# A change to a kernel

A Trainium2 kernel in raw Bass. Each change is traced through the code before it is run; then its result is given, and at the end why.

## The inputs

From the reference program:

~~~python
D_MODEL = 1024
BATCH = 1
SEQ = 128
DEPTH = 1
DEC_BATCH = 1
DEC_SEQ = 1024
PAST_LEN = 256
GRID_W = 64
A_HEADS = 4
A_HEAD_DIM = 64
A_WIDTH = A_HEADS * A_HEAD_DIM
CHUNK = 128
POOL_WINDOWS = (2, 4, 8, 16)
POOL_GROUP = 64
B_WIDTH = len(POOL_WINDOWS) * POOL_GROUP
C_HEADS = 8
QK_NOPE = 64
QK_ROPE = 32
V_DIM = 64
Q_LORA = 384
KV_LORA = 256
C_WIDTH = C_HEADS * V_DIM
MIX_WIDTH = A_WIDTH + B_WIDTH + C_WIDTH
ROPE_AXIS = QK_ROPE // 2
ROPE_THETA = 10000.0
Q_BLOCK = 128
ATTN_SCALE = (QK_NOPE + QK_ROPE) ** -0.5
OFF_U = 0
OFF_V = OFF_U + A_WIDTH
OFF_P = OFF_V + A_WIDTH
OFF_CQ = OFF_P + B_WIDTH
OFF_CKV = OFF_CQ + Q_LORA
OFF_KR = OFF_CKV + KV_LORA
PROJ_COLS = OFF_KR + QK_ROPE
N_EXPERTS = 16
EXPERT_FF = 1024
EC_CAPACITY = 2
NORM_EPS = 1e-6
kernel_name = "hybrid_diffusion_ec_mla_step"
_drawn_inputs = setup_inputs
def setup_inputs(seed: int = 0) -> dict:
    key = jax.random.key(seed)
    ks = jax.random.split(key, 26)
    f32 = jnp.float32
    def nrm(k, shape, scale):
        return jax.random.normal(k, shape, f32) * scale
    return {
        "x_prompt": nrm(ks[0], (BATCH, SEQ, D_MODEL), 1.0),
        "x_sample": nrm(ks[1], (DEC_BATCH, DEC_SEQ, D_MODEL), 1.0),
        "cache_ckv": nrm(ks[2], (DEC_BATCH, DEPTH, PAST_LEN, KV_LORA), 1.0),
        "cache_krope": nrm(ks[3], (DEC_BATCH, DEPTH, PAST_LEN, QK_ROPE), 1.0),
        "c": nrm(ks[4], (DEC_BATCH, D_MODEL), 1.0),
        "c_ctx": nrm(ks[5], (D_MODEL,), 1.0),
        "w_ada": nrm(ks[6], (DEPTH, D_MODEL, 6 * D_MODEL), 0.5 * D_MODEL ** -0.5),
        "b_ada": nrm(ks[7], (DEPTH, 6 * D_MODEL), 0.01),
        "norm1_g": 1.0 + nrm(ks[8], (DEPTH, D_MODEL), 0.05),
        "norm2_g": 1.0 + nrm(ks[9], (DEPTH, D_MODEL), 0.05),
        "w_in": nrm(ks[10], (DEPTH, D_MODEL, PROJ_COLS), D_MODEL ** -0.5),
        "w_s": nrm(ks[11], (DEPTH, A_HEADS, CHUNK, CHUNK), CHUNK ** -0.5),
        "b_s": 1.0 + nrm(ks[12], (DEPTH, A_HEADS, CHUNK), 0.1),
        "w_pool": nrm(ks[13], (DEPTH, len(POOL_WINDOWS), POOL_GROUP, POOL_GROUP), POOL_GROUP ** -0.5),
        "pool_scale": 1.0 + nrm(ks[14], (DEPTH, B_WIDTH), 0.1),
        "q_norm_g": 1.0 + nrm(ks[15], (DEPTH, Q_LORA), 0.05),
        "w_qb": nrm(ks[16], (DEPTH, Q_LORA, C_HEADS * (QK_NOPE + QK_ROPE)), Q_LORA ** -0.5),
        "kv_norm_g": 1.0 + nrm(ks[17], (DEPTH, KV_LORA), 0.05),
        "w_kvb": nrm(ks[18], (DEPTH, KV_LORA, C_HEADS * (QK_NOPE + V_DIM)), KV_LORA ** -0.5),
        "w_out": nrm(ks[19], (DEPTH, MIX_WIDTH, D_MODEL), MIX_WIDTH ** -0.5),
        "w_router": nrm(ks[20], (DEPTH, D_MODEL, N_EXPERTS), D_MODEL ** -0.5),
        "w_e1": nrm(ks[21], (DEPTH, N_EXPERTS, D_MODEL, EXPERT_FF), D_MODEL ** -0.5),
        "w_e3": nrm(ks[22], (DEPTH, N_EXPERTS, D_MODEL, EXPERT_FF), D_MODEL ** -0.5),
        "w_e2": nrm(ks[23], (DEPTH, N_EXPERTS, EXPERT_FF, D_MODEL), EXPERT_FF ** -0.5),
        "final_norm_g": 1.0 + nrm(ks[24], (D_MODEL,), 0.05),
    }
def setup_inputs(seed=0):
    import zlib
    import numpy as np
    out = dict(_drawn_inputs(seed))
    spreads = {}
    factors = {'cache_ckv': 8.0,
     'cache_krope': 8.0,
     'b_ada': 4.416,
     'norm2_g': 5.258,
     'b_s': 4.629,
     'pool_scale': 4.017,
     'q_norm_g': 8.0}
    for name, (base, spread) in spreads.items():
        noise = np.random.default_rng([zlib.crc32(name.encode()), seed]).standard_normal(out[name].shape)
        drawn = base * np.exp(spread * noise) if base else spread * noise
        out[name] = __import__('jax').numpy.asarray(drawn.astype(out[name].dtype))
    for name, factor in factors.items():
        out[name] = (out[name] * factor).astype(out[name].dtype)
    return out
~~~

## The kernel

This version passes the check below. Parts that the changes do not touch are left out, as marked.

~~~python
from contextlib import ExitStack
import numpy as np
import concourse.bass as bass
from concourse import mybir
ALU = mybir.AluOpType
ACT = mybir.ActivationFunctionType
F32 = mybir.dt.float32
U32 = mybir.dt.uint32
AX_X = mybir.AxisListType.X
P = 128
D = 1024
KD = D // P
NS, NPR = 1024, 128
T = NS + NPR
NT = T // P
GROUPS = [(0, 512), (512, 512), (1024, 128)]
GTILES = [range(0, 4), range(4, 8), range(8, 9)]
PAST = 256
KEYS = NS + PAST
# ... lines 20 to 25 left out
NE = 16
CAPS, CAPP = 2 * NS // NE, 2 * NPR // NE
CAP = CAPS + CAPP
PSLOTS = NE * CAPP
YPT = 5120
# ... lines 31 to 33 left out
FLAT_AT = [PAD, PAD + 512, NS + 3 * PAD]
RING = 6
LAST = NT - 1
HALVED = NT - 2
R_TILES = (range(0, 4), range(4, 5), range(5, 6), range(6, 7), range(7, 8), range(8, 9))
PROMPT_GROUP = 5
QUICK = 2
PICKED = T + 1124
# ... lines 42 to 47 left out
        for n, at in ((NS, FLAT_AT[0]), (NPR, FLAT_AT[2])):
# ... lines 49 to 95 left out
def build(nc, x_prompt, x_sample, cache_ckv, cache_krope, c, c_ctx, w_ada, b_ada, norm1_g, norm2_g,
# ... lines 97 to 103 left out
    with ctx:
# ... lines 105 to 108 left out
        ps = ctx.enter_context(nc.psum_tensor("ps", [P, 8, 512], F32))
        bank = [ps[:, b, :] for b in range(8)]
# ... lines 111 to 154 left out
        x2n_p = view(hreg, 8192, D)
        y_rows = [view(hreg, s * D, D) for s in range(2)]
        x2_p = view(hreg, 2048, D)
        pick_p = view(hreg, 3072, PSLOTS)
        pick_gate = view(hreg, 3328, PSLOTS)
        pick_gate_T = view(hreg, 3584, 2, P)
        diag_idx = view(hreg, 3840, PSLOTS)
# ... lines 162 to 164 left out
        diag_gate = view(hreg, 7168, PSLOTS)
# ... lines 166 to 171 left out
        xpT = view(hreg, YPT, KD, PSLOTS)
# ... lines 173 to 181 left out
        aff_p = view(creg, 768, P)
# ... lines 183 to 193 left out
        top_val = view(creg, T + 836, CAP)
# ... lines 195 to 197 left out
        flip_sb = view(creg, PICKED + 96, 3 * P + 1 + NS // P)
        earlier = flip_sb[:, P + 1:2 * P + 1]
# ... lines 200 to 202 left out
        ident, ones = const[:, 0:P], const[:, P:2 * P]
# ... lines 204 to 206 left out
        modT = sb("modT", [P, 2, 48])
        gain1 = sb("gain1", [P, 2, KD])
        gain2 = sb("gain2", [P, 2, KD])
# ... lines 210 to 222 left out
        list_idx = sb("list_idx", [48, CAP], U32)
# ... lines 224 to 272 left out
        rows_mm, rows_out, back_mm, aff_out = (sem(s) for s in ("rows_mm", "rows_out", "back_mm", "aff_out"))
# ... lines 274 to 277 left out
        diag_ok, row_mm, onehot_ok, xp_mm, xp_ok, turn_mm, pgt_ok = (sem(s) for s in (
            "diag_ok", "row_mm", "onehot_ok", "xp_mm", "xp_ok", "turn_mm", "pgt_ok"))
        gated_ok = sem("gated_ok")
# ... lines 281 to 441 left out
        def _(pe):
# ... lines 443 to 459 left out
            for n, job in enumerate(JOBS):
# ... lines 461 to 541 left out
                elif kind == "pool":
# ... lines 543 to 545 left out
                    gn, at = GROUPS[g][1], FLAT_AT[g]
# ... lines 547 to 591 left out
            def score(i, n, ch):
                t, j = divmod(n, 2)
                if n == 0:
                    pe.wait_ge(k_out, i * 3 + ch + 1)
                if n == 1 and ch == 0:
                    pe.wait_ge(q_out, i * 6 + 6)
                if n >= 2 and ch == 0:
                    pe.wait_ge(exp_ok, i * 18 + n - 1)
                if t < NT - 1:
                    k0, kn = ((0, 512), (512, 512), (1024, 256))[ch]
                else:
                    k0, kn = KEYS, NPR
                mm = pe.matmul(bank[3 * (n % 2) + ch][:, 0:kn], qT[:, j, t * P:(t + 1) * P], kT[:, j, k0:k0 + kn],
                               start=True, stop=True)
                if ch == 2 or t == NT - 1:
                    mm.then_inc(s_mm, 1)
# ... lines 608 to 623 left out
            def attend(i, fill):
                def bank_free(user):
                    at = MID_ORDER.index(user)
                    if at < 2:
                        pe.wait_ge(v_out, i * 3 + 2 + at)
                    elif MID_ORDER[at - 2][0] == "turn":
                        turn_out(pe, i, *MID_ORDER[at - 2][1:])
                    else:
                        pe.wait_ge(pv_out, i * NT + MID_ORDER[at - 2][1] + 1)
# ... lines 633 to 641 left out
                def weigh(t):
# ... lines 643 to 646 left out
                    for kt in range(10) if t < NT - 1 else range(10, 11):
                        if kt == 8:
                            turn_out(pe, i, 2 * t + 1, 2)
                        for j in range(2):
                            src = kt if t < NT - 1 else 0
                            mm = pe.matmul(pv_at(t)[64 * j:64 * j + 64, :], v_sb[:, kt, 64 * j:64 * j + 64],
                                           probT[:, 2 * (t % 2) + j, src * P:(src + 1) * P],
# ... lines 654 to 662 stand in the diff
                    turn(n - 2, 1)
                    turn(n - 2, 2)
# ... lines 665 to 672 stand in the diff
                score(i, 17, 0)
                fill(1)
                turn(14, 2)
# ... lines 676 to 686 left out
            def out_proj(x, ks=range(KD)):
                t, hf = divmod(x, 2)
                if ks[0] == 0:
                    if x == 0:
                        pe.wait_ge(w_out_in, 16)
                        evicted(pe, NUM[("pool", 1, 2)])
                    if hf == 0:
                        pe.wait_ge(pv_out, 3 * NT + t + 1)
                    if x >= 6:
                        pe.wait_ge(o_out, x - 1)
                    elif x >= 4:
                        pe.wait_ge(o_out, x - 3)
                for k in ks:
                    mm = pe.matmul(bank[o_bank(x)], mixT[:, k, t * P:(t + 1) * P],
                                   w_out_sb[:, k, hf * 512:(hf + 1) * 512], start=(k == 0), stop=(k == KD - 1))
                if ks[-1] == KD - 1:
                    mm.then_inc(o_mm, 1)
# ... lines 704 to 710 left out
            def h2_turn(t, hf):
                if t < HALVED:
                    pe.wait_ge(x2_ok, t + 1)
                else:
                    pe.wait_ge(x2_late, 2 * (t - HALVED) + hf + 1)
# ... lines 716 to 752 left out
            def shift_spread():
                pe.wait_ge(add_out, 1)
                for cnd in range(2):
                    mm = pe.matmul(bank[7][:, 288 + cnd * NE:288 + (cnd + 1) * NE],
                                   ident[0:2, cnd:cnd + 1].to_broadcast([2, P]), shift_rows[0:2, :], start=True, stop=True)
                mm.then_inc(add_mm, 1)
            def spread_rows(g):
                pe.wait_ge(prob_ok, g + 1)
                at = R_TILES[g][0]
# ... lines 762 to 768 stand in the diff
                                          prob_e[:, t, e:e + 1].to_broadcast([P, P]), ident)
# ... lines 770 to 776 stand in the diff
            def prompt_by_expert():
                pe.wait_ge(prob_ok, PROMPT_GROUP + 1)
                pe.wait_ge(ranked, 1)
# ... lines 780 to 799 stand in the diff
                for t in range(NS // P):
                    if t % 4 == 0:
                        pe.wait_ge(slots_ok, 2 * e + t // 4 + 1)
                    mm = pe.matmul(bank[QUICK_BANK[e]][:, 0:2], onehot[:, t, :], prob_e[:, t, e:NE + 1:NE - e],
                                   start=(t == 0), stop=(t == NS // P - 1))
                mm.then_inc(quick_mm, 1)
            out_proj(4)
# ... lines 807 to 812 left out
            out_proj(5, range(4, 6))
            by_token(0)
            out_proj(5, range(6, KD))
            h2_turn(1, 0)
            h2_turn(1, 1)
            out_proj(6, range(0, 4))
            logits(1)
            out_proj(6, range(4, KD))
# ... lines 821 to 839 stand in the diff
            h2_turn(7, 1)
            spread_rows(3)
            out_proj(16, range(3, 4))
            logits(7)
# ... lines 844 to 852 stand in the diff
            out_proj(17, range(7, KD))
            quick_list(0)
# ... lines 855 to 857 left out
            prompt_by_expert()
            prompt_rows()
# ... lines 860 to 865 stand in the diff
                pe.transpose(o[:, 0:CAPS], x_rows[b][:, k * P:(k + 1) * P], ident).then_inc(tr_mm, 1)
            def back(e, k, q):
                if k == 0:
                    pe.wait_ge(y_out, e * 8 + 8)
                pe.wait_ge(tr_out, q - 1)
# ... lines 871 to 878 stand in the diff
                pe.wait_ge(y_out, 8)
                for a, x in enumerate((list_val, list_idx_f)):
                    mm = pe.transpose(bank[4][:, a * NE:(a + 1) * NE], x[0:NE, :], ident[0:NE, 0:NE])
                mm.then_inc(flip_mm, 1)
            def flipped_lists():
                pe.wait_ge(turned_ok, 1)
                for a in range(2):
                    mm = pe.matmul(bank[5][32:32 + NE, a * P:(a + 1) * P], list_turned[:, a * NE:(a + 1) * NE],
                                   flip_sb[:, 0:P], start=True, stop=True)
                mm.then_inc(flip_mm, 1)
            def merged_lists():
# ... lines 890 to 893 left out
            def expert(half, b, first=False, final=False, lists=()):
                e = half * 2 + b
                pe.wait_ge(xp_put, e + 1)
                for f in range(8):
                    s = f // 4
                    if f % 4 == 0:
                        pe.wait_ge(w1_in[s], e * 16 + 16)
                        pe.wait_ge(w3_in[s], e * 16 + 16)
                    for w, o, freed in ((w1, bank[f % 2], silu_ok), (w3, bank[2 + f % 2], hid_ok)):
                        if not (first and f < 2):
                            pe.wait_ge(freed, e * 8 + f - 1)
                        for k in range(KD):
                            if f == 0 and w is w1 and k in (0, KD - 1):
                                pe.wait_ge(tr_out, e * 16 + (8 if first else 0) - (k == 0))
                            mm = pe.matmul(o[:, 0:CAP], w[s][:, k, (f % 4) * P:(f % 4 + 1) * P], xsT[b][:, k, :],
                                           start=(k == 0), stop=(k == KD - 1))
# ... lines 910 to 928 stand in the diff
                        if dm == 0 and f % 4 == 0:
                            pe.wait_ge(w2_in[f // 4], e * 16 + 16)
                        if dm == 0 and f in (0, 7):
                            pe.wait_ge(hid_ok, e * 8 + 7 + f // 7)
                        mm = pe.matmul(bank[4 + dm % 2][:, 0:CAP], w2[f // 4][:, f % 4, dm * P:(dm + 1) * P],
                                       hidT[:, f, :], start=(f == 0), stop=(f == 7))
                    mm.then_inc(y_mm, 1)
            pe.wait_ge(lg_out, NT)
# ... lines 937 to 943 stand in the diff
            expert(0, 1, lists=(half_lists, flipped_lists, merged_lists))
            expert(1, 0)
            with pe.Fori(1, NE // 2 - 1) as i2:
                expert(i2, 1)
                expert(i2 + 1, 0)
            expert(NE // 2 - 1, 1, final=True)
            for n in range(KD):
                back(NE - 1, n, NE * 16 - 8 + n)
                half = n // 4
                for k in (2 * n - 8 * half, 2 * n - 8 * half + 1):
                    mm = pe.transpose(bank[2 * half + k // 4][:, k % 4 * P:(k % 4 + 1) * P],
                                      ypT[:, k, half * P:(half + 1) * P], ident)
                if k == KD - 1:
                    mm.then_inc(yp_mm, 1)
            for half in range(2):
                pe.wait_ge(yp_out, half + 1)
# ... lines 960 to 964 left out
        def _(act):
# ... lines 966 to 978 left out
            for n, job in enumerate(JOBS):
                kind = job[0]
                o = bank[n % 8]
                if kind in ("ckv", "cq"):
                    g0, gn = GROUPS[job[2]]
                    src = ckvT if kind == "ckv" else cqT
                    at = g0 if job[2] < 2 or kind == "cq" else KEYS
# ... lines 986 to 992 left out
                    act.activation(sq[:, squares % 4, 0:gn], src[:, job[1], at:at + gn], ACT.Square).then_inc(sq_ok, 1)
# ... lines 994 to 1007 left out
                elif kind == "va":
                    if job[1] == 0:
                        act.wait_ge(gain_ok, 1)
                        evicted(act, NUM[("h", 2, KD - 1)])
                        for g, (x, w) in enumerate(GROUPS):
                            for k in range(1, KD, 2):
                                a = act.activation(hT[:, k, x:x + w], hT[:, k, x:x + w], ACT.Identity,
                                                   bias=modT[:, g // 2, k:k + 1], scale=gain1[:, g // 2, k:k + 1])
# ... lines 1016 to 1021 left out
                elif kind == "pool":
                    g0, gn = GROUPS[job[2]]
                    a = act.activation(mixT[:, 2 + job[1], g0:g0 + gn], o[:, 0:gn], ACT.Copy,
                                       scale=vT[:, V_PS + job[1]:V_PS + job[1] + 1])
# ... lines 1026 to 1084 left out
            def rows_evict(g):
                a, z = R_TILES[g][0] * P, (R_TILES[g][-1] + 1) * P
                for e in range(QUICK) if g < 4 else (1,):
                    act.wait_ge(rows_mm, 2 * g + e + 1)
                    act.activation(rank_rows[:, e, a:z], bank[ROWS_BANK[e]][:, 0:z - a], ACT.Copy).then_inc(rows_out, 1)
# ... lines 1090 to 1097 left out
            def x2_scale(p):
                act.wait_ge(rec2_ok, p + 1)
                act.activation(x2n_of(p), x2_of(p), ACT.Copy, scale=rs_x[:, p:p + 1]).then_inc(x2n_ok, 1)
            def half_square(t, hf):
                if hf == 0:
                    if t < LAST:
                        act.wait_ge(xn_st[t % 2], 16 * (t // 2))
                    else:
                        act.wait_ge(var2_ok, HALVED + 1)
                act.wait_ge(x2_late, 2 * (t - HALVED) + hf + 1)
                cols = slice(hf * 512, hf * 512 + 512)
# ... lines 1109 to 1128 left out
            act.activation(stat[0:1, 27:28], ones[0:1, 0:1], ACT.Exp)
# ... lines 1130 to 1132 left out
            act.activation(stat[32:33, 27:28], ones[32:33, 0:1], ACT.Sqrt)
            half_square(8, 0)
            h2_evict(8, 0)
            half_square(8, 1)
            h2_evict(8, 1)
            x2_root(8)
# ... lines 1139 to 1149 stand in the diff
                    act.wait_ge(rows_landed[n], 32)
                elif n == LATE:
                    act.wait_ge(tr_out, NE * 16)
# ... lines 1153 to 1156 left out
                act.activation(fin_squares[n % 2], rows, ACT.Square, accum_out=ss).then_inc(fss_ok, 1)
# ... lines 1158 to 1161 left out
            def expert(e, first=False, final=False):
                for f in range(8):
                    act.wait_ge(h_mm, e * 16 + 2 * f + 1)
# ... lines 1165 to 1173 stand in the diff
                    act.activation(yT[:, dm, :], bank[4 + dm % 2][:, 0:CAPS], ACT.Copy,
                                   scale=modT[:, 0, 40 + dm:41 + dm])
                    act.activation(hreg[:, bass.ds(e * CAPP + YPT + dm * PSLOTS, CAPP)],
                                   bank[4 + dm % 2][:, CAPS:CAP], ACT.Copy,
                                   scale=modT[:, 1, 40 + dm:41 + dm]).then_inc(y_out, 1)
                    if final:
                        if dm > 0:
                            fin_sqrt(dm - 1)
                        fin_square(dm)
            expert(0, first=True)
# ... lines 1184 to 1187 left out
            for half in range(2):
                act.wait_ge(yp_mm, half + 1)
# ... lines 1190 to 1197 left out
        def _(dve):
            steps = [0]
            def then(ins):
                steps[0] += 1
                ins.then_inc(dve_step, 1)
# ... lines 1203 to 1207 left out
            def fold_wq(i, ks=range(3)):
                dve.wait_ge(wq_in, i * 16 + 16)
                for k in ks:
# ... lines 1211 to 1215 left out
                    for s in range(2):
                        ins = dve.tensor_scalar(dst[:, :, :, s, :], src[:, :, :, 1 - s, :], g, None, ALU.mult)
                if ks[-1] == 2:
                    ins.then_inc(wq_ok, 1)
            normed = 0
            for n, job in enumerate(JOBS):
# ... lines 1222 to 1228 left out
                elif kind == "w_s":
                    dve.tensor_copy(wsT[:].rearrange("p h q -> p (h q)"), o).then_inc(out_d, 1)
                    dve.wait_ge(ssx_ok, 3)
                    dve.tensor_scalar(rs_x, ss_x, 1.0 / D, EPS, ALU.mult, ALU.add).then_inc(var_ok, 1)
# ... lines 1233 to 1235 left out
                    for t in range(NT):
                        dve.tensor_scalar(x_sb[:, t, :], x_sb[:, t, :], rx[:, t:t + 1], None,
                                          ALU.mult).then_inc(xn_ok, 1)
# ... lines 1239 to 1243 left out
                elif kind == "mod":
                    r = job[1]
                    v = o.rearrange("p (j g c) -> p g j c", j=4, g=4)
                    for cnd in range(2):
                        ins = dve.tensor_copy(modT[:, cnd, 16 * r:16 * r + 16].rearrange("p (g j) -> p g j", g=4),
                                              v[:, :, :, cnd])
                    ins.then_inc(out_d, 1)
                    if r in (0, 2):
                        evicted(dve, n)
                        gain, at, vn = (gain1, 8, V_N1) if r == 0 else (gain2, 32, V_N2)
                        for cnd in range(2):
                            ins = dve.scalar_tensor_tensor(out=gain[:, cnd, :], in0=modT[:, cnd, at:at + 8], scalar=1.0,
                                                           in1=vT[:, vn:vn + 8], op0=ALU.add, op1=ALU.mult)
                        ins.then_inc(gain_ok, 1)
                    if r == 0:
                        dve.wait_ge(gain_ok, 1)
                        evicted(dve, NUM[("h", 2, KD - 2)])
                        for g, (x, w) in enumerate(GROUPS):
                            for k in range(0, KD, 2):
                                ins = dve.tensor_scalar(hT[:, k, x:x + w], hT[:, k, x:x + w],
                                                        gain1[:, g // 2, k:k + 1], modT[:, g // 2, k:k + 1],
                                                        ALU.mult, ALU.add)
                            ins.then_inc(mod_h_d, 1)
# ... lines 1267 to 1272 left out
                elif kind == "pin":
                    m, g = job[1], job[2]
                    gn = GROUPS[g][1]
                    if (m, g) == (0, 0):
# ... lines 1277 to 1280 left out
                        for s in range(2):
                            ins = dve.tensor_copy(dst[:, :, :, s, :], src[:, :, :, 1 - s, :])
                        ins.then_inc(wrot_ok, 1)
                    dve.tensor_copy(pin[:, m, FLAT_AT[g]:FLAT_AT[g] + gn], o[:, 0:gn]).then_inc(out_d, 1)
                elif kind == "ckv":
                    g0, gn = GROUPS[job[2]]
                    at = g0 if job[2] < 2 else KEYS
                    dve.tensor_copy(ckvT[:, job[1], at:at + gn], o[:, 0:gn]).then_inc(out_d, 1)
# ... lines 1289 to 1291 left out
                elif kind in ("sskv", "ssq"):
# ... lines 1293 to 1297 left out
                    dve.tensor_scalar(r, o[:, 0:gn], 1.0 / width, EPS, ALU.mult, ALU.add).then_inc(nvar_ok, 1)
# ... lines 1299 to 1302 left out
                    if kind == "sskv":
                        at = g0 if g < 2 else KEYS
                        for m in range(2):
                            ins = dve.scalar_tensor_tensor(out=ckvT[:, m, at:at + gn], in0=ckvT[:, m, at:at + gn],
                                                           scalar=vT[:, V_KN + m:V_KN + m + 1], in1=r,
                                                           op0=ALU.mult, op1=ALU.mult)
                        ins.then_inc(out_d, 1)
                    else:
                        dve.wait_ge(rope_in, 32)
                        dve.tensor_tensor(q_mul[:, g0:g0 + gn], q_mul[:, g0:g0 + gn], r, ALU.mult).then_inc(out_d, 1)
                elif kind == "kr":
                    g0, gn = GROUPS[job[1]]
                    at = g0 if job[1] < 2 else KEYS
# ... lines 1316 to 1323 left out
                    dve.tensor_tensor(kT[64:128, 1, at:at + gn], tmp, main, ALU.add).then_inc(out_d, 1)
                elif kind == "gate":
# ... lines 1326 to 1336 left out
                    dve.tensor_tensor(mixT[:, m, g0:g0 + gn], mixT[:, m, g0:g0 + gn], tmp, ALU.mult).then_inc(out_d, 1)
# ... lines 1338 to 1411 left out
            def routing_tables():
# ... lines 1413 to 1415 left out
                for cnd in range(2):
                    ins = dve.tensor_tensor(w_rs[:, cnd, :, :], w_r[:], gain2[:, cnd, :].unsqueeze(2).to_broadcast([P, KD, 32]),
# ... lines 1418 to 1424 left out
            def o_evict(x):
# ... lines 1426 to 1431 left out
                dve.tensor_tensor(x2_of(t)[:, hf * 512:(hf + 1) * 512], bank[o_bank(x)],
                                  g1_rows[:, t // LAST, hf * 512:(hf + 1) * 512], ALU.mult).then_inc(o_out, 1)
# ... lines 1434 to 1440 left out
            def half_add(t, hf):
# ... lines 1442 to 1447 left out
                cols = slice(hf * 512, hf * 512 + 512)
                dve.tensor_tensor(x2_of(t)[:, cols], x2_of(t)[:, cols], again_of(t)[:, cols], ALU.add).then_inc(x2_late, 1)
            def mean2(p):
                dve.wait_ge(ss2_ok, p + 1)
                dve.tensor_scalar(rs_x[:, p:p + 1], ss_x[:, p:p + 1], 1.0 / D, EPS, ALU.mult, ALU.add).then_inc(var2_ok, 1)
            def half_mean(t):
                dve.wait_ge(ss_half, 2 * (t - HALVED) + 2)
                routed(dve.tensor_tensor(ss_x[:, t:t + 1], ss2[:, 0:1], ss2[:, 1:2], ALU.add))
                dve.tensor_scalar(rs_x[:, t:t + 1], ss_x[:, t:t + 1], 1.0 / D, EPS, ALU.mult,
                                  ALU.add).then_inc(var2_ok, 1)
            def norm2(p):
                dve.wait_ge(sqrt2_ok, p + 1)
                dve.reciprocal(rs_x[:, p:p + 1], rs_x[:, p:p + 1]).then_inc(rec2_ok, 1)
# ... lines 1461 to 1463 left out
            def by_token(t):
                dve.wait_ge(tok_mm, t + 1)
                dve.wait_ge(rec2_ok, t + 1)
                dve.scalar_tensor_tensor(out=logit[:, t, :], in0=bank[7][:, t * NE:(t + 1) * NE], scalar=rs_x[:, t:t + 1],
                                         in1=shift_add[:, t // LAST, :], op0=ALU.mult, op1=ALU.add).then_inc(tok_out, 1)
            done = [0]
            def routed(ins):
                done[0] += 1
                ins.then_inc(r_step, 1)
                dve.wait_ge(r_step, done[0])
# ... lines 1474 to 1480 left out
            def normalised(g):
                a, z = R_TILES[g][0], R_TILES[g][-1] + 1
                dve.wait_ge(r_exp, g + 1)
                routed(dve.tensor_reduce(r_stat[:, 1, a:z], prob_e[:, a:z, 0:NE], AX_X, ALU.add))
                routed(dve.reciprocal(r_stat[:, 2, a:z], r_stat[:, 1, a:z]))
                dve.tensor_tensor(prob_e[:, a:z, 0:NE], prob_e[:, a:z, 0:NE],
                                  r_stat[:, 2, a:z].unsqueeze(2).to_broadcast([P, z - a, NE]),
                                  ALU.mult).then_inc(prob_ok, 1)
# ... lines 1489 to 1508 left out
            def counted(e, g):
                a, z = R_TILES[g][0], R_TILES[g][-1] + 1
                own = rank_rows[:, e, a * P:z * P]
                if (e, g) == (0, 4):
                    dve.wait_ge(rows_mm, 9)
                    own = bank[ROWS_BANK[0]][:, 0:P]
                else:
                    dve.wait_ge(rows_out, 2 * g + e + (g < 4))
                for t in range(a):
                    above(e, t, own, ALU.is_gt, a - 1)
                for t in R_TILES[g]:
                    at = (t - a) * P
                    if t:
                        above(e, t, rank_rows[:, e, 0:t * P], ALU.is_ge, 1)
                    above(e, t, own[:, at:], ALU.is_gt, 0)
                    ties(e, t, own[:, at:at + P])
# ... lines 1525 to 1528 left out
            def slots(e):
                n = NS // P // 2
                for half in range(2):
                    tiles = slice(half * n, half * n + n)
                    dve.tensor_tensor(onehot[:, tiles, :], slot_row.unsqueeze(1).to_broadcast([P, n, P]),
                                      rank[:, e, tiles].unsqueeze(2).to_broadcast([P, n, P]),
                                      ALU.is_equal).then_inc(slots_ok, 1)
# ... lines 1536 to 1541 left out
            def probs_out(half):
                r = 32 * half
                dve.wait_ge(back_mm, half + 1)
                dve.tensor_copy(aff[r:r + NE, :], bank[ROWS_BANK[1]][0:NE, :]).then_inc(aff_out, 1)
            def pick(vals, idx, rows, n, last):
                for r in n:
                    v = vals[:, 8 * r:8 * r + 8]
                    routed(dve.max(v, rows))
                    ins = dve.max_index(idx[:, 8 * r:8 * r + 8], v, rows)
                    if r < last:
                        ins = dve.match_replace(rows, v, rows, -1.0)
# ... lines 1553 to 1560 stand in the diff
                                            src[0:NE, CAPS:CAP].unsqueeze(1).to_broadcast([NE, NE, CAPP]),
# ... lines 1562 to 1576 stand in the diff
            logits_out(0)
            mean2(1)
            norm2(1)
# ... lines 1580 to 1583 left out
            norm2(2)
            o_evict(6)
            by_token(1)
            logits_out(2)
            by_token(2)
            o_evict(7)
# ... lines 1590 to 1614 stand in the diff
            by_token(7)
            shifted(4)
            normalised(4)
            o_evict(16)
            half_add(8, 0)
            counted(0, 4)
# ... lines 1621 to 1634 left out
            def gathered(b, k, q):
                dve.wait_ge(tr_mm, q + 1)
                dve.tensor_scalar(xsT[b][:, k, 0:CAPS], bank[6 + k % 2][:, 0:CAPS], gain2[:, 0, k:k + 1],
                                  modT[:, 0, 24 + k:25 + k], ALU.mult, ALU.add).then_inc(tr_out, 1)
            def back(e, b, k, q, first=False, last=False):
# ... lines 1640 to 1643 left out
                if last:
                    if k == 0:
                        dve.wait_ge(late_in, 16)
                    dve.scalar_tensor_tensor(out=y_rows[b][:, k * P:(k + 1) * P], in0=o[:, 0:P],
                                             scalar=picked[:, e:e + 1], in1=y_rows[1 - b][:, k * P:(k + 1) * P],
                                             op0=ALU.mult, op1=ALU.add).then_inc(tr_out, 1)
                    return
                dve.tensor_scalar(y_rows[b][:, k * P:(k + 1) * P], o[:, 0:P],
                                  creg[:, bass.ds(PICKED + e, 1)], None, ALU.mult).then_inc(tr_out, 1)
            def expert(e, b, unscattered=False, final=False, lists=()):
                for f in range(8):
                    dve.wait_ge(silu_ok, e * 8 + f + 1)
                    dve.wait_ge(h_mm, e * 16 + 2 * f + 2)
                    dve.tensor_tensor(hidT[:, f, :], bank[2 + f % 2][:, 0:CAP], silu_h[:, f % 2, :],
# ... lines 1658 to 1665 stand in the diff
            def hidden(e, f):
                dve.wait_ge(silu_ok, e * 8 + f + 1)
                dve.wait_ge(h_mm, e * 16 + 2 * f + 2)
                dve.tensor_tensor(hidT[:, f, :], bank[2 + f % 2][:, 0:CAP], silu_h[:, f % 2, :],
                                  ALU.mult).then_inc(hid_ok, 1)
            def sample_picks(rounds):
                pick(list_val[0:48, :], list_idx[0:48, :], aff[0:48, :], rounds, CAPS // 8 - 1)
            def half_lists():
                routed(dve.tensor_copy(list_idx_f[0:48, :], list_idx[0:48, 0:CAPS]))
                dve.tensor_scalar(list_idx_f[32:48, :], list_idx_f[32:48, :], float(NS // 2), None,
                                  ALU.add).then_inc(list_ok, 1)
            def turned_lists():
                dve.wait_ge(flip_mm, 1)
                dve.tensor_copy(list_turned, bank[4][:, 0:2 * NE]).then_inc(turned_ok, 1)
            def merged_lists():
# ... lines 1681 to 1686 left out
                dve.tensor_tensor(top_val[last, 0:CAPS], first_v, last_v, ALU.max)
                routed(dve.tensor_tensor(diff, first_i, last_i, ALU.subtract))
                routed(dve.tensor_tensor(diff, diff, mask, ALU.mult))
                dve.tensor_tensor(top_idx_f[last, 0:CAPS], diff, last_i, ALU.add).then_inc(merged, 1)
            def picks_out():
                dve.wait_ge(picks_mm, 1)
                dve.tensor_copy(picked[:, QUICK:NE], bank[4][:, QUICK:NE])
# ... lines 1694 to 1700 stand in the diff
                hidden(0, f)
                if f == 2:
                    ranks(1)
# ... lines 1704 to 1719 stand in the diff
                expert(i2 * 2 + 2, 0)
            expert(NE - 1, 1, final=True)
            def fin_var(n):
                _, ss, rs = fin_sets[n]
                dve.wait_ge(fss_ok, n + 1)
                dve.tensor_scalar(rs, ss, 1.0 / D, EPS, ALU.mult, ALU.add).then_inc(fvar_ok, 1)
            def fin_scale(n):
                rows, ss, rs = fin_sets[n]
# ... lines 1728 to 1730 left out
                dve.scalar_tensor_tensor(out=rows, in0=rows, scalar=ss, in1=final_row,
                                         op0=ALU.mult, op1=ALU.mult).then_inc(fin_ok, 1)
# ... lines 1733 to 1750 left out
        def _(pool):
            steps = [0]
            def then(ins):
                steps[0] += 1
                ins.then_inc(pool_step, 1)
# ... lines 1756 to 1775 left out
            for t in range(HALVED):
                pool.wait_ge(o_out, 2 * t + 2)
                pool.wait_ge(xa_in[t % 2], 16 * (t // 2 + 1))
                rows = x2_of(t)
                pool.tensor_tensor(rows, rows, x_again[t % 2], ALU.add).then_inc(x2_ok, 1)
# ... lines 1781 to 1789 left out
            def put_prompt(e):
                pool.tensor_copy(xsT[e % 2][:, :, CAPS:CAP], xpT[:, :, e * CAPP:(e + 1) * CAPP]).then_inc(xp_put, 1)
# ... lines 1792 to 1805 left out
            pool.wait_ge(xp_ok, 1)
# ... lines 1807 to 1832 left out
ACT_TURNS = [(n, ch) for n in range(18) for ch in range(3 if n < 16 else 1) if (n, ch) not in DVE_TURNS]
MID_ORDER = [u for n in range(0, 14, 2) for u in [("weigh", (n - 2) // 2)][:n // 2]
             + [("turn", m, ch) for m in (n, n + 1) for ch in range(3)]]
# ... lines 1836 to 1844 stand in the diff
        'w_e1', 'w_e3', 'w_e2', 'final_norm_g']
_OUTS = [(1, NPR, D), (1, NS, D), (1, 1, NPR, KVL), (1, 1, NPR, ROPE)]
def kernel(**inputs):
# ... lines 1848 to 1860 left out
~~~

## The check

Each version is built for the chip and then run in the instruction-level simulator with its race detector on. The run must end, and the outputs must be finite and agree with the reference within bounds. A version can fail by a data race, a semaphore race, a deadlock, NaN or inf, wrong values, a read of memory that it has not written, or a refusal by the build. The simulator fills memory that was never written with NaN and refuses most reads of bytes that still belong to an earlier tile.

## Change 1, to the kernel above

~~~diff
--- before.py
+++ after.py
@@ -654,9 +654,9 @@
                                            start=(kt in (0, 10)), stop=(kt in (9, 10)))
                     mm.then_inc(pv_mm, 1)
                 for n in range(2, 16, 2):
+                    score(i, n, 0)
                     if n >= 4:
                         weigh((n - 4) // 2)
-                    score(i, n, 0)
                     score(i, n, 1)
                     turn(n - 2, 0)
                     score(i, n, 2)
@@ -665,8 +665,8 @@
                     for ch in range(3):
                         score(i, n + 1, ch)
                         turn(n - 1, ch)
+                score(i, 16, 0)
                 weigh(6)
-                score(i, 16, 0)
                 fill(0)
                 turn(14, 0)
                 turn(14, 1)
@@ -762,7 +762,7 @@
                 for e in range(QUICK):
                     if g:
                         pe.wait_ge(rows_out, 2 * g + e - 1)
-                    if g == 2 and e == 1:
+                    if g == 3 and e == 1:
                         pe.wait_ge(aff_out, 1)
                     for t in R_TILES[g]:
                         mm = pe.transpose(bank[ROWS_BANK[e]][:, (t - at) * P:(t - at + 1) * P],
@@ -770,7 +770,7 @@
                     mm.then_inc(rows_mm, 1)
             def sample_by_expert(half):
                 pe.wait_ge(prob_ok, (1, 5)[half])
-                pe.wait_ge(rows_out, (4, 9)[half])
+                pe.wait_ge(rows_out, (6, 9)[half])
                 for t in range(4 * half, 4 * half + 4):
                     mm = pe.transpose(bank[ROWS_BANK[1]][0:NE, t % 4 * P:(t % 4 + 1) * P], prob_e[:, t, 0:NE], ident)
                 mm.then_inc(back_mm, 1)
@@ -780,20 +780,23 @@
                 pe.transpose(bank[3][0:NE, 0:P], prob_e[:, LAST, 0:NE], ident).then_inc(back_mm, 1)
             def prompt_rows():
                 pe.wait_ge(diag_ok, 1)
-                for a, x in enumerate((diag_idx, diag_gate)):
-                    mm = pe.matmul(bank[3][:, a * PSLOTS:(a + 1) * PSLOTS], ones[0:NE, :], x[0:NE, :], start=True, stop=True)
-                mm.then_inc(row_mm, 1)
-            def prompt_features(k):
-                if k == 0:
+                for half in range(2):
+                    for a, x in enumerate((diag_idx, diag_gate)):
+                        mm = pe.matmul(bank[3][:, (2 * half + a) * P:(2 * half + a + 1) * P], ones[0:NE, :],
+                                       x[0:NE, half * P:(half + 1) * P], start=True, stop=True)
+                    mm.then_inc(row_mm, 1)
+            def prompt_features(half, k):
+                if half == 0 and k == 0:
                     pe.wait_ge(onehot_ok, 1)
                     pe.wait_ge(x2n_ok, NT)
                     pe.wait_ge(o_out, 2 * NT)
                     pe.wait_ge(quick_ok, 1)
-                elif k == 4:
+                elif half == 1 and k == 0:
+                    pe.wait_ge(onehot_ok, 2)
                     pe.wait_ge(h2_out, 2 * NT)
-                mm = pe.matmul(bank[XP_BANK[k // 2]][:, k % 2 * PSLOTS:(k % 2 + 1) * PSLOTS],
-                               x2n_p[:, k * P:(k + 1) * P], pick_p, start=True, stop=True)
-                if k % 2:
+                mm = pe.matmul(bank[XP_BANK[half][k // 4]][:, k % 4 * P:(k % 4 + 1) * P],
+                               x2n_p[:, k * P:(k + 1) * P], pick_p[:, half * P:(half + 1) * P], start=True, stop=True)
+                if k % 4 == 3:
                     mm.then_inc(xp_mm, 1)
             def quick_list(e):
                 pe.wait_ge(lg_out, NT) if e else pe.wait_ge(o_out, 2 * LAST + 1)
@@ -821,19 +824,19 @@
             by_token(1)
             for p in range(3, 8):
                 if p > 3:
-                    out_proj(2 * p, range(0, 4))
-                    if p > 4:
-                        spread_rows(p - 5)
-                    out_proj(2 * p, range(4, KD))
+                    out_proj(2 * p)
                 h2_turn(p - 1, 0)
                 h2_turn(p - 1, 1)
-                out_proj(2 * p + 1, range(0, 4))
+                out_proj(2 * p + 1, range(0, 1))
+                if p > 4:
+                    spread_rows(p - 5)
+                if p == HALVED:
+                    sample_by_expert(0)
+                out_proj(2 * p + 1, range(1, 4))
                 logits(p - 1)
                 out_proj(2 * p + 1, range(4, 6))
                 by_token(p - 1)
                 out_proj(2 * p + 1, range(6, KD))
-                if p == 6:
-                    sample_by_expert(0)
             out_proj(16, range(0, 1))
             h2_turn(7, 0)
             out_proj(16, range(1, 3))
@@ -844,9 +847,9 @@
             out_proj(16, range(4, 6))
             by_token(7)
             out_proj(16, range(6, KD))
-            out_proj(17, range(0, 1))
+            out_proj(17, range(0, 2))
             spread_rows(4)
-            out_proj(17, range(1, 5))
+            out_proj(17, range(2, 5))
             h2_turn(8, 0)
             out_proj(17, range(5, 7))
             sample_by_expert(1)
@@ -860,6 +863,8 @@
             def gathered(half, b, k, q, first=False):
                 if k == 0:
                     pe.wait_ge(rows_in[b], half * 16 + 16)
+                    if b == 1:
+                        pe.wait_ge(pgt_ok, 1)
                 if not (first and k < 2):
                     pe.wait_ge(tr_out, q - 1)
                 o = bank[6 + k % 2]
@@ -871,8 +876,9 @@
                 o = bank[6 + k % 2]
                 pe.transpose(o[:, 0:P], yT[:, k, :], ident).then_inc(tr_mm, 1)
             def gate_turned():
+                pe.wait_ge(gated_ok, 2)
                 for half in range(2):
-                    mm = pe.transpose(bank[5][:, half * P:(half + 1) * P], pick_gate[:, half * P:(half + 1) * P], ident)
+                    mm = pe.transpose(bank[7][:, half * P:(half + 1) * P], pick_gate[:, half * P:(half + 1) * P], ident)
                 mm.then_inc(turn_mm, 1)
             def half_lists():
                 pe.wait_ge(list_ok, 1)
@@ -910,19 +916,22 @@
                         mm.then_inc(h_mm, 1)
                     for k in (() if first else (2 * f, 2 * f + 1) if final and f < 4 else () if final else (f,)):
                         back(e - 1, k, e * 16 + k)
-                    if first and f == 1:
+                    if first and f == 0:
+                        for k in range(KD):
+                            prompt_features(1, k)
+                    if first and f == 2:
                         gate_turned()
                     if first and f == 3:
                         quick_list(1)
-                    if lists and f in (1, 3, 5):
-                        lists[f // 2]()
+                    if lists and f in (2, 4, 6):
+                        lists[f // 2 - 1]()
                 if lists:
                     pe.wait_ge(picks_ok, 1)
                 for dm in range(8):
                     if not final:
                         gathered(half + b, 1 - b, dm, e * 16 + 8 + dm)
-                    if first and dm == 1:
-                        pe.wait_ge(pgt_ok, 1)
+                    if first and dm == 0:
+                        pe.wait_ge(xp_ok, 2)
                     if not (first and dm < 2):
                         pe.wait_ge(y_out, e * 8 + dm - 1)
                     for f in range(8):
@@ -937,7 +946,7 @@
             pe.wait_ge(tok_out, NT)
             for k in range(KD):
                 gathered(0, 0, k, k, first=True)
-                prompt_features(k)
+                prompt_features(0, k)
             pe.wait_ge(xp_ok, 1)
             pe.wait_ge(aff_out, 2)
             expert(0, 0, first=True)
@@ -1139,11 +1148,14 @@
             act.activation(stat[64:65, 27:28], ones[64:65, 0:1], ACT.Exp)
             x2_scale(8)
             router_exp(5)
-            for k in range(KD):
-                act.wait_ge(xp_mm, k // 2 + 1)
-                ins = act.activation(xpT[:, k, :], bank[XP_BANK[k // 2]][:, k % 2 * PSLOTS:(k % 2 + 1) * PSLOTS],
-                                     ACT.Identity, bias=modT[:, 1, 24 + k:25 + k], scale=gain2[:, 1, k:k + 1])
-            ins.then_inc(xp_ok, 1)
+            def features_out(half):
+                slots_of = slice(half * P, half * P + P)
+                for k in range(KD):
+                    act.wait_ge(xp_mm, 2 * half + k // 4 + 1)
+                    ins = act.activation(xpT[:, k, slots_of], bank[XP_BANK[half][k // 4]][:, k % 4 * P:(k % 4 + 1) * P],
+                                         ACT.Identity, bias=modT[:, 1, 24 + k:25 + k], scale=gain2[:, 1, k:k + 1])
+                ins.then_inc(xp_ok, 1)
+            features_out(0)
             def fin_square(n):
                 rows, ss, _ = fin_sets[n]
                 if n < LATE:
@@ -1165,9 +1177,11 @@
                     if not (first and f < 2):
                         act.wait_ge(hid_ok, e * 8 + f - 1)
                     act.activation(silu_h[:, f % 2, :], bank[f % 2][:, 0:CAP], ACT.Silu).then_inc(silu_ok, 1)
-                    if first and f == 2:
+                    if first and f == 1:
+                        features_out(1)
+                    if first and f == 3:
                         act.wait_ge(turn_mm, 1)
-                        act.activation(pick_gate_T, bank[5][:, 0:2 * P].rearrange("p (h t) -> p h t", h=2),
+                        act.activation(pick_gate_T, bank[7][:, 0:2 * P].rearrange("p (h t) -> p h t", h=2),
                                        ACT.Copy).then_inc(pgt_ok, 1)
                 for dm in range(8):
                     act.wait_ge(y_mm, e * 8 + dm + 1)
@@ -1553,8 +1567,13 @@
                     routed(ins)
             def prompt_diagonals():
                 dve.wait_ge(back_mm, 3)
-                routed(dve.tensor_copy(aff_p[0:NE, :], bank[3][0:NE, 0:P]))
-                pick(top_val[0:NE, CAPS:CAP], list_idx[0:NE, CAPS:CAP], aff_p[0:NE, :], range(2), 1)
+                rows = bank[3][0:NE, 0:P]
+                first, second = (slice(CAPS + 8 * r, CAPS + 8 * r + 8) for r in range(2))
+                routed(dve.max(top_val[0:NE, first], rows))
+                dve.match_replace(aff_p[0:NE, :], top_val[0:NE, first], rows, -1.0)
+                routed(dve.max_index(list_idx[0:NE, first], top_val[0:NE, first], rows))
+                routed(dve.max(top_val[0:NE, second], aff_p[0:NE, :]))
+                routed(dve.max_index(list_idx[0:NE, second], top_val[0:NE, second], aff_p[0:NE, :]))
                 routed(dve.tensor_copy(top_idx_f[0:NE, CAPS:CAP], list_idx[0:NE, CAPS:CAP]))
                 for out, src in ((diag_idx, top_idx_f), (diag_gate, top_val)):
                     ins = dve.tensor_tensor(out[0:NE, :].rearrange("p (e s) -> p e s", e=NE),
@@ -1562,15 +1581,20 @@
                                             ident[0:NE, 0:NE].unsqueeze(2).to_broadcast([NE, NE, CAPP]), ALU.mult)
                 ins.then_inc(diag_ok, 1)
             def prompt_picks():
-                dve.wait_ge(row_mm, 1)
-                dve.tensor_scalar(pick_p, bank[3][:, 0:PSLOTS], flip_sb[:, P:P + 1], None,
-                                  ALU.is_equal).then_inc(onehot_ok, 1)
-                dve.wait_ge(onehot_ok, 1)
-                dve.tensor_tensor(pick_gate, pick_p, bank[3][:, PSLOTS:2 * PSLOTS], ALU.mult).then_inc(gated_ok, 1)
+                for half in range(2):
+                    cols = slice(half * P, half * P + P)
+                    dve.wait_ge(row_mm, half + 1)
+                    dve.tensor_scalar(pick_p[:, cols], bank[3][:, 2 * half * P:(2 * half + 1) * P], flip_sb[:, P:P + 1], None,
+                                      ALU.is_equal).then_inc(onehot_ok, 1)
+                for half in range(2):
+                    cols = slice(half * P, half * P + P)
+                    dve.wait_ge(onehot_ok, half + 1)
+                    dve.tensor_tensor(pick_gate[:, cols], pick_p[:, cols], bank[3][:, (2 * half + 1) * P:(2 * half + 2) * P],
+                                      ALU.mult).then_inc(gated_ok, 1)
             mean2(0)
-            norm2(0)
             dve.wait_ge(add_mm, 1)
             dve.tensor_copy(shift_rows[0:2, :], bank[7][0:2, 256:256 + NE]).then_inc(add_out, 1)
+            norm2(0)
             o_evict(4)
             dve.wait_ge(add_mm, 2)
             dve.tensor_copy(shift_add.rearrange("p c e -> p (c e)"), bank[7][:, 288:288 + 2 * NE]).then_inc(add_out, 1)
@@ -1590,25 +1614,25 @@
             for p in range(4, 8):
                 if p > 4:
                     normalised(p - 5)
-                if p == HALVED:
-                    probs_out(0)
                 mean2(p - 1)
                 norm2(p - 1)
                 o_evict(2 * p)
                 if p == HALVED:
                     half_add(7, 0)
-                if p > 4:
-                    counted(0, p - 5)
+                if p > 5:
+                    counted(1, p - 6)
                 logits_out(p - 1)
                 by_token(p - 1)
                 shifted(p - 4)
+                if p == HALVED:
+                    probs_out(0)
                 o_evict(2 * p + 1)
                 if p == HALVED:
                     half_add(7, 1)
-                if p in (5, 6):
-                    counted(1, p - 5)
-            normalised(3)
-            half_mean(7)
+                    normalised(3)
+                    half_mean(7)
+                if p > 4:
+                    counted(0, p - 5)
             logits_out(7)
             norm2(7)
             counted(0, 3)
@@ -1658,8 +1682,8 @@
                                       ALU.mult).then_inc(hid_ok, 1)
                     for k in ((2 * f, 2 * f + 1) if final and f < 4 else () if final else (f,)):
                         back(e - 1, 1 - b, k, e * 16 + k, first=unscattered)
-                    if lists and f in (1, 3, 5):
-                        lists[f // 2]()
+                    if lists and f in LIST_STEPS:
+                        lists[LIST_STEPS.index(f)]()
                 for dm in range(8):
                     if not final:
                         gathered(1 - b, dm, e * 16 + 8 + dm)
@@ -1694,7 +1718,6 @@
                 dve.tensor_copy(pick_s[:, QUICK:NE], bank[4][:, NE + QUICK:2 * NE]).then_inc(picks_ok, 1)
             for k in range(KD):
                 gathered(0, k, k)
-            at = 0
             for f in range(8):
                 if f < 3:
                     counted(1, f + 2)
@@ -1704,16 +1727,15 @@
                     slots(1)
                 elif f == 3:
                     quick_out(1)
-                n = (0, 0, 0, 2, 2, 2, 2, 2)[f]
-                sample_picks(range(at, at + n))
-                at += n
+                elif f > 3:
+                    sample_picks(range(2 * f - 8, 2 * f - 6))
             for dm in range(8):
                 gathered(1, dm, 8 + dm)
-                if at < CAPS // 8:
-                    sample_picks(range(at, at + 1))
-                    at += 1
-            half_lists()
-            expert(1, 1, unscattered=True, lists=(turned_lists, merged_lists, picks_out))
+                if dm % 2:
+                    sample_picks(range(8 + dm // 2, 9 + dm // 2))
+            sample_picks(range(12, 14))
+            expert(1, 1, unscattered=True, lists=(lambda: sample_picks(range(14, 16)), half_lists, turned_lists,
+                                                  merged_lists, picks_out))
             expert(2, 0, unscattered=True)
             with dve.Fori(1, NE // 2 - 1) as i2:
                 expert(i2 * 2 + 1, 1)
@@ -1836,9 +1858,10 @@
 MID_ORDER += [("weigh", 6)] + [("turn", n, ch) for n in (14, 15) for ch in range(3)]
 MID_ORDER += [("turn", 16, 0), ("turn", 17, 0), ("weigh", 7), ("weigh", 8)]
 MID_BANK = {u: 6 + at % 2 for at, u in enumerate(MID_ORDER)}
-XP_BANK = (1, 2, 4, 5)
+LIST_STEPS = (0, 1, 2, 4, 6)
+XP_BANK = ((1, 2), (4, 5))
 ROWS_BANK = (3, 0)
-QUICK_BANK = (1, 4)
+QUICK_BANK = (1, 6)
 LAST_SQ = {2 * g + 1: ("sskv", g) for g in range(3)} | {6 + 3 * g + 2: ("ssq", g) for g in range(3)}
 _INS = ['x_prompt', 'x_sample', 'cache_ckv', 'cache_krope', 'c', 'c_ctx', 'w_ada', 'b_ada', 'norm1_g', 'norm2_g',
         'w_in', 'w_s', 'b_s', 'w_pool', 'pool_scale', 'q_norm_g', 'w_qb', 'kv_norm_g', 'w_kvb', 'w_out', 'w_router',
~~~

### Trace

1. Hunks in order.
- attend: `score(i, n, 0)` and `score(i, 16, 0)` move ahead of `weigh`; banks 0-5 against 6-7.
- spread_rows: the `aff_out` wait moves from g 2 to g 3. sample_by_expert(0) waits rows_out 6 instead of 4.
- prompt_rows: four 128-column matmuls into bank 3, row_mm incremented twice.
- prompt_features: halves, banks (1, 2) and (4, 5), an increment at k%4==3.
- PE loop: spread_rows(p-5) and sample_by_expert(0) move inside out_proj(2p+1); spread_rows(4) moves one k later.
- gathered: pgt_ok wait for b 1. gate_turned: bank 5 becomes 7, with a gated_ok wait.
- expert: features half 1 at f 0, gate at f 2, lists at f 2, 4, 6, xp_ok 2 before dm 0.
- ACT: features_out(half), gate copy from bank 7 at f 3.
- DVE: prompt_diagonals reads bank 3 directly; prompt_picks goes by half; norm2(0) moves; the p loop is reordered; sample_picks and the lists are redistributed.
- Constants: LIST_STEPS, XP_BANK, QUICK_BANK[1] = 6.

2. attend. score(n,0) waits `exp_ok, i * 18 + n - 1`; for n = 16 that is 15, so exp 14 has freed bank 0. Could that wait depend on the weigh now behind it? The ACT body for exp and the pv eviction lines are left out. Scores use banks 0-5 and weigh uses MID_BANK 6/7, whose order is unchanged, so no printed line shows a fault.

3. spread_rows and bank 0. rows_evict increments rows_out twice for each g below 4: 2, 4, 6 after g 0, 1, 2. At p = 7 the PE issues spread_rows(2), then sample_by_expert(0) waits 6, so bank 0 has been read by ACT. The next bank 0 user is spread_rows(3), e = 1, with `aff_out, 1`. The bank hand-over is ordered.

4. Deadlock at p = 7? DVE runs o_evict(14), half_add(7,0), counted(1,1), logits_out(6), by_token(6), shifted(3), probs_out(0), then o_evict(15). probs_out(0) needs back_mm 1, which needs rows_out 6 from ACT. Could ACT place rows_evict(2) behind half_square(7,1), which needs x2_late 2 and so o_evict(15)? The old DVE ran counted(0,2), waiting rows_out 5, before o_evict(15), and ACT is unchanged there. Its rows_evict(2) therefore precedes that square, and the e = 1 eviction follows e = 0 directly in the same loop. No cycle.

5. Counts of `counted`. e = 0: p 5, 6, 7 give g 0, 1, 2, then 3 and 4. e = 1: p 6, 7 give g 0, 1, then `counted(1, f + 2)` gives 2, 3, 4. All five groups each. counted(1,1) waits rows_out 4, available at p = 6.

6. DVE prompt_diagonals. Round 0: max from bank 3, match_replace into aff_p, routed max_index; then max over aff_p. The match_replace result is read after an intervening waited DVE op, on a strict FIFO engine. Each instruction has at most one PSUM tensor, legal for VectorE. Slices are CAPS..CAPS+8 and +8..+16; CAPP = 16. aff_p is written in all 128 columns before it is read.

7. prompt_rows and prompt_picks. The PE waits diag_ok once, then:
half 0: idx to `bank[3]` columns 0:128, gate to 128:256, `mm.then_inc(row_mm, 1)`, giving 1;
half 1: idx to 256:384, gate to 384:512, row_mm = 2.
Columns fit 512. DVE: `dve.wait_ge(row_mm, half + 1)`, so at row_mm = 1 it reads `bank[3][:, 0:P]` over 128 partitions. What keeps the PE out of bank 3 meanwhile? Between the first increment and half 1's matmuls there is no wait; they are already queued. DVE is waiting for exactly that increment, so its read starts while the PE writes columns 256:512 of the same bank and the same four quadrants. The Trainium skill's "PSUM — Partial Sum Buffer" says a TensorE write and a VectorE read of one bank and quadrant collide even at disjoint columns, and must be guarded by bank. The old form incremented row_mm only after both matmuls, so it had no such overlap. Bytes are disjoint, so only a bank-level check sees it.

8. Could DVE simply be late? prompt_diagonals increments diag_ok from DVE itself. Whatever stands between the two DVE calls is left out; if prompt_picks follows directly, overlap is likely. Even a late DVE would be late only by timing: no wait orders the first is_equal after half 1's matmuls.

9. prompt_features. Half 0 fills bank 1 (k 0-3) and bank 2 (k 4-7); increments at 3 and 7 match ACT's `xp_mm, 2 * half + k // 4 + 1`, one bank per count. Half 1 writes banks 4/5 after `onehot_ok, 2` and `h2_out, 2 * NT`. expert(0) starts after xp_ok 1; y matmuls in banks 4/5 start after `xp_ok, 2`. This pair is kept by bank.

10. Bank 3 reuse by expert(0) at f = 1: the tr_out 8 wait at f 0 comes after DVE's gathers. The exact call site of prompt_picks is left out. gate_turned waits gated_ok 2, only at f 2. If prompt_picks precedes the gather loop, bank 3 has been read.

11. Gate turn in bank 7: PE f 2, ACT copy at f 3, then gathered for b = 1 waits `pgt_ok, 1`. The first gathers were drained by tr_out 8. quick_list(1) uses bank 6 at f 3; gathered k = 0 into bank 6 waits rows_in[1], presumably fed by the quick list (its lines are left out).

12. Lists. sample_picks rounds: f 4-7 give 0..7, odd dm give 8..11, then 12, 13, then 14, 15: sixteen = CAPS/8. DVE steps 0, 1, 2, 4, 6 run picks, half_lists, turned, merged, out. PE at f 2 waits list_ok 1 (DVE f 1); DVE f 2 waits flip_mm 1 after the PE's f 2; f 4 and f 6 pair likewise. No cycle.

13. xpT's second half: put_prompt for e ≥ 8 comes long after the PE passed xp_ok 2. The pool's own waits are left out, but the slots 128:256 are written during expert 0.

14. Weighing. The handshakes for aff_out, features, gate turn and lists close. What stays open is bank 3: half 1's matmuls and DVE's read of half 0 have no order between them. It is met in the routing tail, before the experts. The forecast is a PSUM bank conflict; the doubt is whether the detector works by bank or only by bytes.

Verdict before the run: it fails with a data race (chance of passing: 42 in 100).

### Result

The version failed with a data race.

~~~text
PsumBankConflict: PSUM bank conflict (core 0): DVE READ(ps) and the earlier PE WRITE(ps) both use PSUM bank 3, partitions 0-31, and nothing orders them: the earlier instruction is PE instruction #2663 and engine DVE is only synchronized with PE instructions through #2661.
Prior Instruction I-2922 :  PE Matmult out=[dt.float32@ps_set+1920:[[4096, 128], [1, 128]]] in=[dt.float32@hreg_set+7296:[[9216, 16], [1, 128]], dt.float32@const_set+128:[[256, 16], [1, 128]]] start_tensor_calc=True stop_tensor_calc=True tile_size=(32, 128) tile_position=(0, 0)  update:S[row_mm]++1
Current Instruction I-6986 : DVE TensorScalarPtr wait:S[row_mm]>=1 out=[dt.float32@hreg_set+3072:[[9216, 128], [1, 128]]] in=[dt.float32@ps_set+1536:[[4096, 128], [1, 128]], dt.float32@creg_set+2500:[[2816, 128], [1, 1]]] op0=AluOpType.is_equal reverse0=False op1=AluOpType.bypass reverse1=False apply_transpose=False is_tensor_scalar_addr=False is_scalar_tensor_tensor=False is_tensor_tensor_scan=False negate_second_output=False  update:S[onehot_ok]++1
~~~

## Trying a fix

Step 7 found it: PE #2663 is half 1's gate matmul into bank 3, raising `row_mm` to 2, while the DVE `is_equal` on columns 0:128 waits only for 1. The DVE wait must cover both halves; one changed line supplies that.

~~~diff
--- before.py
+++ after.py
@@ -1584,5 +1584,5 @@
                 for half in range(2):
                     cols = slice(half * P, half * P + P)
-                    dve.wait_ge(row_mm, half + 1)
+                    dve.wait_ge(row_mm, 2)
                     dve.tensor_scalar(pick_p[:, cols], bank[3][:, 2 * half * P:(2 * half + 1) * P], flip_sb[:, P:P + 1], None,
                                       ALU.is_equal).then_inc(onehot_ok, 1)
~~~

With `row_mm` at 2, all four matmuls into bank 3 precede every read in `prompt_picks`. The PE reaches 2 after `diag_ok` alone, so no cycle arises. The halves of `prompt_features` use separate banks and keep their counts. The remaining risk is a fault hidden later: the gate turn in bank 7, the quick list in bank 6, or the redistributed lists, whose partners are partly left out. A pass is more likely than not. Chance of passing: 75 in 100.

The patched version passed the check.

The pass confirms that the wait for 2 closes the reported conflict, and that no further fault shows in the check; the patched version was not run on a chip. The patch cures the fault and gives up the overlap of half 0's `is_equal` with half 1's matmuls. "The DVE wait must cover both halves" is too strong: a separate bank for half 1, with its own ordering, could also do. The printed lines show no second place to mend.

## Why change 1 failed

The rule that decides the case is in the message and in the Trainium skill's PSUM page: order a TensorE write and a VectorE read by bank and quadrant, not by address. Before the change the kernel ran both matmuls ahead of its single `row_mm` increment, so the reader's wait covered every write of `prompt_rows` to the bank.

A chip is exposed too where the two accesses overlap in time: the skill says a TensorE write against a VectorE read of one bank and quadrant collides even at disjoint columns, and that the reader mostly gets wrong data. Whether they overlap on a chip was not measured.

The trace in hindsight. The forecast of a failure was right, and step 7 decided it. The result settles step 14's doubt: the detector works by bank, since the read and the reported write share no byte. Step 8's doubt is settled as well, because the report needs only a missing order and not an overlap in time. For the same reason step 7's "its read starts while the PE writes" says more than the report shows. Steps 2, 3, 4, 10, 11, 12 and 13 rested partly on left-out lines (exp, `o_bank`, ACT order, the `prompt_picks` call site, rows_in, `merged_lists`, the pool's waits). The trace named no second fault, and the patched version showed none.

To carry over. When one completion increment over a PSUM bank is split into several so that a reader can start early, check whether the writer's later matmuls still go to that bank in the quadrants being read, with nothing ordering them against the read; disjoint columns do not separate them.
